# A change to a kernel

A Trainium2 kernel in Tile. Each change is traced through the code before it is run; then its result is given, and at the end why.

## The inputs

From the reference program:

~~~python
D_MODEL = 1024
BATCH = 1
SEQ = 512
DEPTH = 2
HEAD_DIM = 64
HEADS_PER_GROUP = 8
DILATION_GROUPS = ((128, 1), (512, 4), (2048, 16))
N_GROUPS = len(DILATION_GROUPS)
N_ATTN_HEADS = N_GROUPS * HEADS_PER_GROUP
QKV_WIDTH = N_ATTN_HEADS * HEAD_DIM
ATTN_OUT = HEADS_PER_GROUP * HEAD_DIM
CONV_WIDTH = D_MODEL
CONV_K = 3
D_FF = ((8 * D_MODEL // 3) + 127) // 128 * 128
IN_WIDTH = 3 * QKV_WIDTH + 3 * CONV_WIDTH + 2 * D_MODEL
NUM_BUCKETS = 32
MAX_DISTANCE = 2048
BLOCK = 128
N_SUB = 3
EPS = 1e-6
NEG_INF = -1e30
kernel_name = "hybrid_macaron_conv_dilated_attn"
_drawn_inputs = setup_inputs
def setup_inputs(seed: int = 0) -> dict:
    key = jax.random.key(seed)
    ks = jax.random.split(key, 16)
    f32 = jnp.float32
    def nrm(k, shape, fan_in):
        return jax.random.normal(k, shape, f32) * (fan_in ** -0.5)
    return {
        "x": jax.random.normal(ks[0], (BATCH, SEQ, D_MODEL), f32),
        "c": jax.random.normal(ks[1], (BATCH, D_MODEL), f32),
        "ada_w": nrm(ks[2], (DEPTH, D_MODEL, N_SUB * 3 * D_MODEL), D_MODEL),
        "ada_b": 0.02 * jax.random.normal(ks[3], (DEPTH, N_SUB * 3 * D_MODEL), f32),
        "norm_g": 1.0 + 0.05 * jax.random.normal(ks[4], (DEPTH, N_SUB, D_MODEL), f32),
        "ffn_w_gate": nrm(ks[5], (DEPTH, 2, D_MODEL, D_FF), D_MODEL),
        "ffn_w_up": nrm(ks[6], (DEPTH, 2, D_MODEL, D_FF), D_MODEL),
        "ffn_w_down": nrm(ks[7], (DEPTH, 2, D_FF, D_MODEL), D_FF),
        "w_in": nrm(ks[8], (DEPTH, D_MODEL, IN_WIDTH), D_MODEL),
        "conv_w": nrm(ks[9], (DEPTH, CONV_K, CONV_WIDTH), CONV_K),
        "w_conv_out": nrm(ks[10], (DEPTH, CONV_WIDTH, D_MODEL), CONV_WIDTH),
        "w_attn_out": nrm(ks[11], (DEPTH, ATTN_OUT, D_MODEL), ATTN_OUT),
        "w_o": nrm(ks[12], (DEPTH, D_MODEL, D_MODEL), D_MODEL),
        "rel_bias": 0.5 * jax.random.normal(ks[13], (NUM_BUCKETS, N_ATTN_HEADS), f32),
        "final_g": 1.0 + 0.05 * jax.random.normal(ks[14], (D_MODEL,), f32),
    }
def setup_inputs(seed=0):
    import zlib
    import numpy as np
    out = dict(_drawn_inputs(seed))
    spreads = {}
    factors = {}
    for name, (base, spread) in spreads.items():
        noise = np.random.default_rng([zlib.crc32(name.encode()), seed]).standard_normal(out[name].shape)
        drawn = base * np.exp(spread * noise) if base else spread * noise
        out[name] = __import__('jax').numpy.asarray(drawn.astype(out[name].dtype))
    for name, factor in factors.items():
        out[name] = (out[name] * factor).astype(out[name].dtype)
    return out
~~~

## The kernel

This version passes the check below.

~~~python
from contextlib import ExitStack
import numpy as np
import concourse.bass as bass
import concourse.tile as tile
from concourse import mybir
from concourse._compat import with_exitstack
from concourse.masks import make_identity
F32 = mybir.dt.float32
F32R = mybir.dt.float32r
AF = mybir.ActivationFunctionType
ALU = mybir.AluOpType
AX = mybir.AxisListType
P = 128
D = 1024
S = 512
NC = D // P
DEPTH = 2
DFF = 2816
QKV = 1536
EPS = 1e-6
NEG = -1e30
BUCKETS = 32
MAX_DISTANCE = 2048
DILATIONS = (1, 4, 16)
C_Q, C_K, C_V, C_B, C_C, C_H, C_GC, C_GA = 0, 1536, 3072, 4608, 5632, 6656, 7680, 8704
FF_PARTS = ((0, 6), (6, 12), (12, 16), (16, 19), (19, 22))
LAST = 3
YLEN = 384
N_R, N_F, RAWS = 36, 25, 4
AHEAD = 4
CONV_STEPS = (4, 8)
RATE_FIRST, RATE_FFN, RATE_MIX = 0.8, 0.4, 0.2
def bucket_rows():
    exact = BUCKETS // 2
    out = np.zeros((BUCKETS + 1, 3, YLEN), np.float32)
    for g, dil in enumerate(DILATIONS):
        for y in range(YLEN):
            delta = 255 - y
            if g == 0:
                ok, dist = 0 <= delta <= 128, delta
            elif g == 1:
                ok, dist = 0 <= delta <= 127, delta * 4
            else:
                ok, dist = 0 <= delta <= 127 and delta % 4 == 0, delta * 4
            if not ok:
                out[BUCKETS, g, y] = NEG
                continue
            d = np.maximum(np.array([dist]), 1).astype(np.float32)
            large = exact + (np.log(d / exact) / np.log(MAX_DISTANCE / exact) * (BUCKETS - exact)).astype(np.int32)
            large = np.minimum(large, BUCKETS - 1)
            out[int(np.where(dist < exact, dist, large)[0]), g, y] = 1.0
    return out.reshape(BUCKETS + 1, 3 * YLEN)
class Slots:
    def __init__(self, buf, n):
        self.buf, self.free = buf, list(range(n))
    def take(self, n=1):
        for i in self.free:
            if all(i + j in self.free for j in range(n)):
                for j in range(n):
                    self.free.remove(i + j)
                return Slot(self, i, n)
        raise ValueError("no slot is free")
class Slot:
    def __init__(self, home, i, n):
        self.home, self.i, self.n = home, i, n
        self.ap = home.buf[:, i] if n == 1 else home.buf[:, i:i + n].rearrange("p a b -> p (a b)")
    def give(self):
        self.home.free += range(self.i, self.i + self.n)
@with_exitstack
def trunk(ctx: ExitStack, tc: tile.TileContext, x, c, ada_w, ada_b, norm_g, ffn_w_gate, ffn_w_up, ffn_w_down,
          w_in, conv_w, w_conv_out, w_attn_out, w_o, rel_bias, final_g, buckets, out):
    nc = tc.nc
    V, A, T, G = nc.vector, nc.scalar, nc.tensor, nc.gpsimd
    const = ctx.enter_context(tc.tile_pool(name="const", bufs=1))
    wp = ctx.enter_context(tc.tile_pool(name="wp", bufs=3))
    sp = ctx.enter_context(tc.tile_pool(name="sp", bufs=2))
    ps = ctx.enter_context(tc.tile_pool(name="ps", bufs=1, space=bass.MemoryType.PSUM))
    dr = ctx.enter_context(tc.tile_pool(name="dr", bufs=1, space=bass.MemoryType.DRAM))
    R = Slots(const.tile([P, N_R, S], F32R, name="slots_r"), N_R)
    F = Slots(const.tile([P, N_F, S], F32, name="slots_f"), N_F)
    BANKS = {"mm": 4, "at": 2, "o": 2}
    def bank(tag):
        return ps.tile([P, S], F32, tag=tag, bufs=BANKS[tag], name=tag)
    turn = [0]
    def any_bank():
        turn[0] += 1
        return bank(("mm", "mm", "at", "mm", "mm", "o", "at", "o")[turn[0] % 8])
    def f(ap):
        return ap.bitcast(F32)
    def sub(out_, a, b):
        V.tensor_tensor(out_, a, b, op=ALU.subtract)
    attending = []
    modulating = {"gen": None, "rate": 0.0, "due": 0.0}
    now = [0]
    def tick():
        now[0] += 1
        if modulating["gen"] is not None:
            modulating["due"] += modulating["rate"]
            while modulating["due"] >= 1.0:
                modulating["due"] -= 1.0
                next(modulating["gen"], None)
        for s in list(attending):
            if s["at"] > now[0]:
                continue
            wait = next(s["gen"], None)
            if wait is None:
                attending.remove(s)
            elif wait:
                s["at"] = now[0] + wait
                return
    def finish_attending():
        while attending:
            tick()
    def modulate(*gens):
        def one_by_one():
            for rate, g in gens:
                modulating["rate"] = rate
                yield from g
        modulating.update(gen=one_by_one(), rate=1.0, due=0.0)
    def finish_modulating():
        for _ in modulating["gen"]:
            pass
    def load(*srcs):
        raw = wp.tile([P, 8, 2 * P], F32, tag="raw", bufs=RAWS, name="raw")
        col = 0
        for s in srcs:
            kc, n = s.shape[0] // P, s.shape[1]
            nc.sync.dma_start(raw[:, :kc, col:col + n], s.rearrange("(k p) m -> p k m", p=P))
            col += n
        return raw
    class Unit:
        def __init__(self, raw, kc, col):
            self.raw, self.kc, self.col = raw, kc, col
            self.parts = {}
        def split(self, part=None, eng=None):
            for i in range(-(-self.kc // 4)) if part is None else (part,):
                if i in self.parts:
                    continue
                n = min(4, self.kc - 4 * i)
                hi, lo = R.take(), R.take()
                src = self.raw[:, 4 * i:4 * i + n, self.col:self.col + P]
                hv, lv = (s.ap[:, :n * P].rearrange("p (k m) -> p k m", m=P) for s in (hi, lo))
                A.copy(hv, src)
                (eng or V).tensor_tensor(lv, src, f(hv), op=ALU.subtract)
                self.parts[i] = hi, lo
        def __call__(self, k):
            hi, lo = self.parts[k // 4]
            c_ = slice(k % 4 * P, k % 4 * P + P)
            return hi.ap[:, c_], lo.ap[:, c_]
        def give(self):
            for pair in self.parts.values():
                for s in pair:
                    s.give()
    def halves_of(raw, kc):
        return [Unit(raw, kc, 0), Unit(raw, kc, P)]
    count = [0]
    def step(dst, w, xs, cols, first, last, ticks=True):
        (hi, lo), (xh, xl) = w, xs
        T.matmul(dst, hi, xh[:, cols], start=first, stop=False)
        T.matmul(dst, hi, xl[:, cols], start=False, stop=False)
        T.matmul(dst, lo, xh[:, cols], start=False, stop=last)
        count[0] += 1
        if ticks and count[0] % 2 == 0:
            tick()
    ALL = slice(0, S)
    HALF = (slice(0, S // 2), slice(S // 2, S))
    def project(jobs, rhs, kc):
        for _, u in jobs:
            u.split()
        for k in range(kc):
            for dst, u in jobs:
                step(dst, u(k), rhs(k), ALL, k == 0, k == kc - 1)
        for _, u in jobs:
            u.give()
    ident = const.tile([P, P], F32, name="ident")
    make_identity(nc, ident)
    ones = const.tile([P, 1], F32, name="ones")
    G.memset(ones, 1.0)
    minus_half = const.tile([P, 4], F32, name="minus_half")
    G.memset(minus_half, -0.5)
    xT = const.tile([P, NC, S], F32, name="xT")
    hh = const.tile([P, NC, S], F32R, name="hh")
    hl = const.tile([P, NC, S], F32R, name="hl")
    def h(k):
        return hh[:, k], hl[:, k]
    vec = const.tile([P, 2 * 72 + 112], F32, name="vec")
    V_C, V_N, V_CW, V_F = 144, 152, 200, 248
    def rows(srcs, col):
        n = sum(s.shape[0] for s in srcs)
        st = sp.tile([P, P], F32, tag="rows", bufs=2, name="rows")
        at = 0
        for s in srcs:
            nc.scalar.dma_start(st[at:at + s.shape[0]], s)
            at += s.shape[0]
        def end():
            pt = bank("at")
            T.transpose(pt[:, :n], st[:n], ident[:n, :n])
            V.tensor_copy(vec[:, col:col + n], pt[:, :n])
        return end
    mods, ready = {}, set()
    def mod(l, s, j):
        if (l, s, j) not in mods:
            mods[l, s, j] = const.tile([P, NC], F32, name=f"mod{l}{s}{j}")
        return mods[l, s, j]
    def modulation_end(l, s, j, dst, src, k):
        n = dst.shape[1]
        b = l * 72 + s * 24 + j * 8 + k
        V.tensor_tensor(dst, src, vec[:, b:b + n], op=ALU.add)
        if j == 1:
            g = V_N + l * 24 + s * 8 + k
            V.scalar_tensor_tensor(dst, dst, 1.0, vec[:, g:g + n], op0=ALU.add, op1=ALU.mult)
        elif j == 2 and s != 1:
            V.tensor_scalar(dst, dst, 0.5, None, op0=ALU.mult)
    def weighted(acc, w, k):
        if k == 0:
            V.tensor_scalar(acc, w, cs[:, 0:1], None, op0=ALU.mult)
        else:
            V.scalar_tensor_tensor(acc, w, cs[:, k:k + 1], acc, op0=ALU.mult, op1=ALU.add)
    def partition_sums(acc):
        flat = F.take()
        V.transpose(flat.ap, acc)
        part = sp.tile([P, 16], F32, tag="part", bufs=2, name="part")
        V.tensor_reduce(part, flat.ap.rearrange("p (j i) -> p j i", i=32), op=ALU.add, axis=AX.X)
        flat.give()
        four = sp.tile([32, 4, 16], F32, tag="four", bufs=2, name="four")
        for a in range(4):
            G.tensor_copy(four[:, a], part[32 * a:32 * a + 32])
        one = sp.tile([32, 16], F32, tag="one", bufs=2, name="one")
        V.tensor_reduce(one, four.rearrange("p a j -> p j a"), op=ALU.add, axis=AX.X)
        dot = sp.tile([P, 4], F32, tag="dot", bufs=2, name="dot")
        for a in range(4):
            G.tensor_copy(dot[32 * a:32 * a + 32], one.rearrange("p (k a) -> p a k", a=4)[:, a])
        return dot
    def modulation(l, s, j):
        m = mod(l, s, j)
        ahead = []
        def fetch(n):
            if n < 2 * NC:
                w = F.take()
                col = s * 3 * D + j * D + n // NC * S
                nc.sync.dma_start(w.ap, ada_w[l, n % NC * P:(n % NC + 1) * P, col:col + S])
                ahead.append(w)
        for n in range(AHEAD):
            fetch(n)
        for half in range(2):
            acc_slot = F.take()
            acc = acc_slot.ap
            for k in range(NC):
                w = ahead.pop(0)
                weighted(acc, w.ap, k)
                w.give()
                fetch(half * NC + k + AHEAD)
                yield
            yield
            dot = partition_sums(acc)
            acc_slot.give()
            yield
            modulation_end(l, s, j, m[:, 4 * half:4 * half + 4], dot, 4 * half)
            if half:
                ready.add((l, s, j))
            yield
    def rstd_of(st, n, eng=V):
        w = sp.tile([P, 4, 4], F32, tag="rs", bufs=3, name="rs")
        ms, q, e = (w[:, k, :n] for k in range(3))
        eng.tensor_scalar(ms, st, 1.0 / D, EPS, op0=ALU.mult, op1=ALU.add)
        G.tensor_tensor(q, ms, minus_half[:, :n], op=ALU.pow)
        G.tensor_tensor(e, q, q, op=ALU.mult)
        G.tensor_tensor(e, e, ms, op=ALU.mult)
        G.tensor_scalar(e, e, -0.5, 1.5, op0=ALU.mult, op1=ALU.add)
        G.tensor_tensor(q, q, e, op=ALU.mult)
        return q
    def broadcast(q, n):
        rb = bank("at")
        for r in range(n):
            T.transpose(rb[:, r * P:(r + 1) * P], q[:, r:r + 1].to_broadcast([P, P]), ident)
        return rb
    def modulated(l, s, k, rb, cols):
        a, b = mods[l, s, 1][:, k:k + 1], mods[l, s, 0][:, k:k + 1]
        n = cols.stop - cols.start
        t, u = F.take(), F.take()
        V.tensor_tensor(t.ap[:, :n], xT[:, k, cols], rb[:, :n], op=ALU.mult)
        A.activation(hh[:, k, cols], t.ap[:, :n], AF.Identity, bias=b, scale=a)
        if k % 2:
            G.tensor_scalar(u.ap[:, :n], t.ap[:, :n], a, b, op0=ALU.mult, op1=ALU.add)
        else:
            A.activation(u.ap[:, :n], t.ap[:, :n], AF.Identity, bias=b, scale=a)
        sub(hl[:, k, cols], u.ap[:, :n], f(hh[:, k, cols]))
        t.give()
        u.give()
    def residual(m, acc, gate, cols=ALL):
        V.scalar_tensor_tensor(xT[:, m, cols], acc, gate[:, m:m + 1], xT[:, m, cols], op0=ALU.mult, op1=ALU.add)
    class Norm:
        def __init__(self, half):
            self.cols, self.sq = HALF[half], []
        def add(self, m):
            s = F.take()
            sq = s.ap[:, :S // 2]
            A.activation(sq, xT[:, m, self.cols], AF.Square)
            if 0 < m < NC - 2:
                acc = self.sq[0].ap[:, :S // 2]
                G.tensor_tensor(acc, acc, sq, op=ALU.add)
                s.give()
            else:
                self.sq.append(s)
        def rstd(self):
            st = bank("at")
            for r in range(2):
                for n, s in enumerate(self.sq):
                    T.matmul(st[:, r:r + 1], s.ap[:, r * P:(r + 1) * P], ones, start=n == 0, stop=n == len(self.sq) - 1)
            for s in self.sq:
                s.give()
            return rstd_of(st[:, :2], 2)
    class Last:
        def __init__(self, src):
            rows_ = src.rearrange("(k p) m -> p k m", p=P)
            raws = []
            for k, n in ((0, 2), (2, 1)):
                raw = wp.tile([P, 8, 2 * P], F32, tag="raw", bufs=RAWS, name="raw")
                raws.append(raw.rearrange("p a b -> p (a b)")[:, :n * D].rearrange("p (k m) -> p k m", k=n))
                nc.sync.dma_start(raws[-1], rows_[:, k:k + n])
            self.slots, self.units = [], []
            for m in range(0, NC, 2):
                mine = [R.take() for _ in range(3)]
                self.slots += mine
                third = mine[2].ap.rearrange("p (i t m) -> p i t m", i=2, t=2)
                for i in range(2):
                    v = mine[i].ap.rearrange("p (t k m) -> p t k m", t=2, k=2)
                    for raw, hi, lo in ((raws[0], v[:, 0], v[:, 1]),
                                        (raws[1], third[:, i, 0:1], third[:, i, 1:2])):
                        w = raw[:, :, (m + i) * P:(m + i + 1) * P]
                        A.copy(hi, w)
                        sub(lo, w, f(hi))
                    self.units.append(((v[:, 0, 0], v[:, 1, 0]), (v[:, 0, 1], v[:, 1, 1]),
                                       (third[:, i, 0], third[:, i, 1])))
        def __call__(self, m, k):
            return self.units[m][k]
        def give(self):
            for s in self.slots:
                s.give()
    def finish(src, rhs, gate, norms, hook, done=None):
        w = Last(src)
        for half in range(2):
            for j in range(4):
                pd = bank("o" if half else "mm")
                for i in range(2):
                    for k in range(LAST):
                        step(pd[:, HALF[i]], w(2 * j + i, k), rhs(k), HALF[half], k == 0, k == LAST - 1, ticks=False)
                if half:
                    hook(j)
                for m in (2 * j, 2 * j + 1):
                    residual(m, pd[:, HALF[m % 2]], gate, HALF[half])
                    norms[half].add(m)
                for m in (2 * j, 2 * j + 1):
                    if done:
                        done(m, half)
        w.give()
    def boundary(src, rhs, gate, l, s, units):
        norms = Norm(0), Norm(1)
        rb = {}
        def hook(j):
            if j == 0:
                rb["q"] = norms[0].rstd()
            elif j == 1:
                rb[0] = broadcast(rb["q"], 2)
            else:
                modulated(l, s, j - 2, rb[0], HALF[0])
        for u in units:
            u.split()
        finish(src, rhs, gate, norms, hook)
        dsts = [bank("mm") for _ in units]
        for half in range(2):
            for k in range(NC):
                if half or k > 1:
                    modulated(l, s, k, rb[half], HALF[half])
                for dst, u in zip(dsts, units):
                    step(dst[:, HALF[half]], u(k), h(k), HALF[half], k == 0, k == NC - 1, ticks=False)
                if not half and k == 0:
                    rb["q"] = norms[1].rstd()
                elif not half and k == 2:
                    rb[1] = broadcast(rb["q"], 2)
        for u in units:
            u.give()
        return dsts
    def down(src, rhs, kc, sub_layer):
        for j in range(4):
            raw = load(src[:, 2 * j * P:(2 * j + 2) * P])
            if j == 0:
                while sub_layer not in ready:
                    next(modulating["gen"])
            gate = mods[sub_layer]
            jobs = [(any_bank(), u) for u in halves_of(raw, kc)]
            project(jobs, rhs, kc)
            for i, (pd, _) in enumerate(jobs):
                residual(2 * j + i, pd, gate)
    def gate_up(l, i):
        held = {}
        def get(m):
            if m not in held:
                g, u = (halves_of(load(w[l, i][:, m * P:(m + 2) * P]), NC) for w in (ffn_w_gate, ffn_w_up))
                held[m], held[m + 1] = (g[0], u[0]), (g[1], u[1])
            return held.pop(m)
        get.held = held
        return get
    def ffn(l, i, get, first):
        acts = {}
        def swiglu(m, pg, pu):
            t = F.take()
            A.activation(t.ap, pg, AF.Silu)
            V.tensor_tensor(t.ap, t.ap, pu, op=ALU.mult)
            hi, lo = R.take(), R.take()
            A.copy(hi.ap, t.ap)
            sub(lo.ap, t.ap, f(hi.ap))
            t.give()
            acts[m] = hi, lo
        def up(part):
            for m in range(*part):
                if m < len(first):
                    pg, pu = first[m]
                else:
                    g, u = get(m)
                    pg, pu = any_bank(), any_bank()
                    project([(pg, g)], h, NC)
                    project([(pu, u)], h, NC)
                swiglu(m, pg, pu)
        def rhs(lo):
            return lambda k: (acts[lo + k][0].ap, acts[lo + k][1].ap)
        def down_part(part):
            lo, hi = part
            down(ffn_w_down[l, i][lo * P:hi * P], rhs(lo), hi - lo, (l, 2 * i, 2))
            for m in range(lo, hi):
                for s in acts.pop(m):
                    s.give()
        for part in FF_PARTS[:-2]:
            up(part)
            down_part(part)
        up(FF_PARTS[-2])
        up(FF_PARTS[-1])
        down_part(FF_PARTS[-2])
        lo, hi = FF_PARTS[-1]
        def give():
            for m in range(lo, hi):
                for s in acts.pop(m):
                    s.give()
        return ffn_w_down[l, i][lo * P:hi * P], rhs(lo), mods[l, 2 * i, 2], give
    def blocks(ap):
        return ap.rearrange("p (r b i) -> p r b i", r=4, b=4)
    def stored(ap, g):
        if g:
            return blocks(ap)
        return ap.rearrange("p (b r i) -> p r b i", r=4, b=4)
    def exchanged(dst, src):
        for a in range(4):
            for b in range(4):
                G.tensor_copy(dst[32 * b:32 * b + 32, a], src[32 * a:32 * a + 32, b])
    def attention_biases(hp):
        nat, sb0, sb = F.take(), F.take(), F.take()
        nv, b0 = (s.ap.rearrange("p (e y) -> p e y", e=2) for s in (nat, sb0))
        for r in range(4):
            nc.sync.dma_start(nv[32 * r:32 * r + 32], bass.AP(
                tensor=toe.tensor, offset=toe.offset + (2 * hp) * P * YLEN + r * (YLEN - 1) + 127,
                ap=[[4 * (YLEN - 1), 32], [P * YLEN, 2], [1, 256]]))
        for e in range(2):
            G.tensor_copy(b0[:, e].rearrange("p (k r i) -> p k r i", k=2, r=4),
                          nv[:, e].rearrange("p (k i r) -> p k r i", k=2, r=4))
        nat.give()
        bias = [b0]
        bv = sb.ap.rearrange("p (g e y) -> p g e y", g=2, e=2)
        for g in (1, 2):
            nc.sync.dma_start(bv[:, g - 1], bass.AP(
                tensor=toe.tensor, offset=toe.offset + (8 * g + 2 * hp) * P * YLEN + 255,
                ap=[[YLEN - 1, P], [P * YLEN, 2], [1, P]]))
            bias.append(bv[:, g - 1].rearrange("p e y -> p (e y)"))
        return bias, (sb0, sb)
    def attention(hp, box, outs):
        def has(*names):
            return all(n in box and now[0] >= box[n][0] + 4 for n in names)
        def columns(name):
            return sp.tile([P, 4, 2], F32, tag=name, bufs=2, name=name)
        bias, bias_slots = attention_biases(hp)
        mx = [columns(f"mx{g}") for g in range(3)]
        mx0 = columns("mx0x")
        lg = {}
        for g in range(3):
            while not has(("q", g), ("k", g)):
                yield 0
            qh, ql = (s.ap for s in box["q", g][1])
            kh, kl = (s.ap.rearrange("p (e k) -> p e k", e=2) for s in box["k", g][1])
            def scores(dst, qs, ks):
                T.matmul(dst, qh[:, qs], kh[:, :, ks], start=True, stop=False)
                T.matmul(dst, qh[:, qs], kl[:, :, ks], start=False, stop=False)
                T.matmul(dst, ql[:, qs], kh[:, :, ks], start=False, stop=True)
            for t in range(2 if g else 4):
                pd = bank("at")
                s = F.take()
                lg[g, t] = s
                if g:
                    for i in range(2):
                        qs = slice((2 * t + i) * P, (2 * t + i + 1) * P)
                        scores(pd[:, i * 256:(i + 1) * 256], qs, qs)
                    dst, src = (a.rearrange("p (r y) -> p r y", r=2) for a in (s.ap, pd))
                    b = bias[g][:, None, :].to_broadcast([P, 2, 256])
                    top, keys = mx[g][:, 2 * t:2 * t + 2].rearrange("p r e -> p (r e)"), P
                    n = S
                else:
                    keys = 2 * P if t else P
                    n = 2 * keys
                    scores(pd[:, :n], slice(t * P, (t + 1) * P), slice((t + 1) * P - keys, (t + 1) * P))
                    dst, src = (a[:, :n].rearrange("p (e y) -> p e y", e=2) for a in (s.ap, pd))
                    b = bias[0][:, :, 256 - keys:]
                    top = mx[0][:, t]
                V.scalar_tensor_tensor(dst, src, 0.125, b, op0=ALU.mult, op1=ALU.add)
                V.tensor_reduce(top, s.ap[:, :n].rearrange("p (a y) -> p a y", y=keys), op=ALU.max, axis=AX.X)
                yield 1
            for n in "qk":
                for s in box[n, g][1]:
                    s.give()
            if g == 0:
                exchanged(mx0, mx[0])
        for s in bias_slots:
            s.give()
        top, ng0 = columns("top"), columns("ng0")
        V.tensor_tensor(top, mx[1], mx[2], op=ALU.max)
        V.tensor_tensor(top, top, mx0, op=ALU.max)
        V.tensor_scalar(top, top, -1.0, None, op0=ALU.mult)
        exchanged(ng0, top)
        while not has(("v", 0)):
            yield 0
        vf = box["v", 0][1]
        pv = bank("at")
        for k in range(4):
            T.transpose(pv[:, k * P:(k + 1) * P], vf.ap[:, k * P:(k + 1) * P], ident)
        vh, vl = R.take(), R.take()
        A.copy(vh.ap, pv)
        sub(vl.ap, pv, f(vh.ap))
        vf.give()
        yield 1
        while not has(("v", 1), ("v", 2)):
            yield 0
        def values(g, kb):
            if g == 0:
                return (s.ap[:, kb * P:kb * P + P] for s in (vh, vl))
            c_ = kb % 2 * 256 + hp % 2 * P
            return (s.ap[:, c_:c_ + P] for s in box["v", g][1][kb // 2])
        sums = [columns(f"sm{g}") for g in range(3)]
        sums0 = columns("sm0x")
        po = [bank("o"), bank("o")]
        first = [True, True]
        def exps(g, t):
            if g:
                todo = [(lg[g, t].ap[:, i * P:(i + 1) * P], 2 * t + i // 2, i % 2) for i in range(4)]
            else:
                todo = []
                for b in ((0, 1), (2,), (3,), ())[t]:
                    n = 2 * P if b else P
                    todo += [(lg[0, b].ap[:, e * n:(e + 1) * n], b, e) for e in range(2)]
            mine = top if g else ng0
            for ap, k, e in todo:
                A.activation(ap, ap, AF.Exp, bias=mine[:, k, e:e + 1], accum_out=sums[g][:, k, e:e + 1])
        def probs_t(g, t):
            pt = bank("at")
            n = S
            if g:
                for i in range(4):
                    T.transpose(pt[:, i * P:(i + 1) * P], lg[g, t].ap[:, i * P:(i + 1) * P], ident)
                lg.pop((g, t)).give()
            else:
                nb = 2 if t < 3 else 1
                n = nb * 256
                p5 = pt[:, :n].rearrange("p (r e b i) -> p e b r i", r=4, e=2, b=nb)
                for e in range(2):
                    own = lg[0, t].ap[:, e * 256 + 128:e * 256 + 256] if t else lg[0, 0].ap[:, e * P:(e + 1) * P]
                    T.transpose(p5[:, e, 0], own, ident)
                    if nb == 2:
                        T.transpose(p5[:, e, 1], lg[0, t + 1].ap[:, e * 256:e * 256 + 128], ident)
                lg.pop((0, t)).give()
            th, tl = R.take(), R.take()
            A.copy(th.ap[:, :n], pt[:, :n])
            sub(tl.ap[:, :n], pt[:, :n], f(th.ap[:, :n]))
            return th, tl
        def weigh(g, t, probs):
            th, tl = (s.ap for s in probs)
            def add(bk, dst, kb, ph, pl):
                vh, vl = values(g, kb)
                for a, b in ((vh, ph), (vh, pl), (vl, ph)):
                    T.matmul(dst, a, b, start=first[bk], stop=True, skip_group_check=True)
                    first[bk] = False
            for i in range(2):
                if g:
                    c_ = slice(i * 256, (i + 1) * 256)
                    add(t, po[t][:, c_], 2 * t + i, th[:, c_], tl[:, c_])
                else:
                    n = 64 if t < 3 else 32
                    c_ = slice(i * 4 * n, (i + 1) * 4 * n)
                    dst = po[i].rearrange("p (a q) -> p a q", a=4)[:, :, 32 * t:32 * t + n]
                    add(i, dst, t, *(a[:, c_].rearrange("p (a q) -> p a q", a=4) for a in (th, tl)))
            for s in probs:
                s.give()
        items = [(g, t) for g in (1, 2) for t in range(2)] + [(0, t) for t in range(4)]
        probs = {}
        for i in range(len(items) + 2):
            if i < len(items):
                exps(*items[i])
            if 0 <= i - 1 < len(items):
                probs[i - 1] = probs_t(*items[i - 1])
            if i >= 2:
                weigh(*items[i - 2], probs.pop(i - 2))
            yield 1
            if i == len(items) - 1:
                exchanged(sums0, sums[0])
        spent = [vh, vl]
        if hp % 2:
            spent += [s for g in (1, 2) for pair in box["v", g][1] for s in pair]
        for s in spent:
            s.give()
        V.tensor_tensor(sums[1], sums[1], sums[2], op=ALU.add)
        V.tensor_tensor(sums[1], sums[1], sums0, op=ALU.add)
        V.reciprocal(sums[1], sums[1])
        wide = F.take()
        V.tensor_copy(wide.ap.rearrange("p (a i) -> p a i", a=8),
                      sums[1].rearrange("p r e -> p (r e)")[:, :, None].to_broadcast([P, 8, 64]))
        yield 2
        pi = bank("at")
        for k in range(4):
            T.transpose(pi[:, k * P:(k + 1) * P], wide.ap[:, k * P:(k + 1) * P], ident)
        wide.give()
        o = F.take()
        A.copy(o.ap, pi)
        for e in range(2):
            hs = slice(64 * e, 64 * e + 64)
            for t in range(2):
                ov = o.ap[hs, 256 * t:256 * t + 256].rearrange("p (r q) -> p r q", r=2)
                V.tensor_tensor(ov, ov, po[t][hs].rearrange("p (r e q) -> p r e q", r=2, e=2)[:, :, e], op=ALU.mult)
        outs[hp] = o
        yield 1
    def proj(u, tag="mm"):
        pd = bank(tag)
        project([(pd, u)], h, NC)
        return pd
    def qk_columns(hp):
        return [(n, g, c_ + g * 512 + hp * P) for g in range(3) for n, c_ in (("q", C_Q), ("k", C_K))]
    def w_units(l, *cols):
        return halves_of(load(*(w_in[l][:, c_:c_ + P] for c_ in cols)), NC)[:len(cols)]
    def w_pair(w, m, kc=NC):
        return halves_of(load(w[:, m * P:(m + 2) * P]), kc)
    def mixer_first(l):
        cols = qk_columns(0)
        return w_units(l, cols[0][2], cols[1][2]) + w_units(l, cols[2][2], cols[3][2])
    def mixer(l, first):
        outs = {}
        conv = []
        space = R.take(8)
        padded = Slots(R.buf[:, space.i:space.i + 8], 8)
        for i in range(8):
            hs = slice(64, P) if i % 2 == 0 else slice(0, 64)
            G.memset(f(padded.buf[hs, i]), 0.0)
        def deliver(box, n, g, pd):
            if n == "v":
                s = F.take()
                A.copy(stored(s.ap, g), blocks(pd))
                box[n, g] = now[0], s
                return
            if n == "q":
                hi, lo = R.take(), R.take()
                A.copy(stored(hi.ap, g), blocks(pd))
                sub(stored(lo.ap, g), blocks(pd), f(stored(hi.ap, g)))
                box[n, g] = now[0], (hi, lo)
                return
            hi, lo = padded.take(2), padded.take(2)
            for e in range(2):
                hs = slice(64 * e, 64 * e + 64)
                dh, dl = (stored(s.ap[hs, e * S:(e + 1) * S], g) for s in (hi, lo))
                src = blocks(pd[hs])
                A.copy(dh, src)
                sub(dl, src, f(dh))
            box[n, g] = now[0], (hi, lo)
        def conv_pair(m):
            uu = []
            for i, u in enumerate(w_pair(w_in[l], C_C // P + m)):
                pd = proj(u)
                s = F.take()
                A.copy(s.ap, pd)
                uu.append(s)
                yield
            for i, u in enumerate(w_pair(w_in[l], C_H // P + m)):
                pd = proj(u)
                s, y = uu[i], F.take()
                V.tensor_tensor(s.ap, s.ap, pd, op=ALU.mult)
                u4, y4 = (a.ap.rearrange("p (r i) -> p r i", r=4) for a in (s, y))
                w = [vec[:, v:v + 1] for v in (V_CW + l * 24 + t * 8 + m + i for t in range(3))]
                V.tensor_scalar(y.ap, s.ap, w[2], None, op0=ALU.mult)
                def tap(o, a, t):
                    V.scalar_tensor_tensor(o, a, w[t], o, op0=ALU.mult, op1=ALU.add)
                tap(y4[:, 1:4], u4[:, 0:3], 1)
                tap(y4[:, 0, 1:], u4[:, 3, :-1], 1)
                tap(y4[:, 2:4], u4[:, 0:2], 0)
                tap(y4[:, 0:2, 1:], u4[:, 2:4, :-1], 0)
                s.give()
                conv.append(y)
                yield
            for i, u in enumerate(w_pair(w_in[l], C_B // P + m)):
                pd = proj(u)
                V.tensor_tensor(conv[m + i].ap, conv[m + i].ap, pd, op=ALU.mult)
                yield
        def values_turned(g, hp):
            raw = load(w_in[l][:, C_V + g * 512 + hp * P:C_V + g * 512 + (hp + 2) * P])
            banks = [bank("mm"), bank("mm")]
            for k in range(NC):
                if k % 2 == 0:
                    hi, lo = R.take(), R.take()
                    src = raw[:, k:k + 2].rearrange("p k m -> p (k m)")
                    A.copy(hi.ap, src)
                    sub(lo.ap, src, f(hi.ap))
                wh, wl = (s.ap[:, k % 2 * 256:k % 2 * 256 + 256] for s in (hi, lo))
                for r in range(4):
                    xh, xl = (a[:, r * P:(r + 1) * P] for a in h(k))
                    dst = banks[r // 2][:, HALF[r % 2]]
                    for n, (a, b) in enumerate(((xh, wh), (xl, wh), (xh, wl))):
                        T.matmul(dst, a, b, start=k == 0 and r % 2 == 0 and n == 0, stop=True, skip_group_check=True)
                tick()
                if k % 2:
                    hi.give()
                    lo.give()
            got = []
            for pd in banks:
                hi, lo = R.take(), R.take()
                A.copy(hi.ap, pd)
                sub(lo.ap, pd, f(hi.ap))
                got.append((hi, lo))
            for i in range(2):
                boxes[hp + i]["v", g] = now[0], got
        boxes = [{} for _ in range(4)]
        convs = (None for m in range(0, NC, 2) for _ in conv_pair(m))
        for hp in range(4):
            box = boxes[hp]
            attending.append({"gen": attention(hp, box, outs), "at": 0})
            cols = qk_columns(hp)
            done = 0
            if hp == 0:
                for (n, g, _), pd in zip(cols, first):
                    deliver(box, n, g, pd)
                done = len(first)
            for j in range(done, len(cols), 2):
                for (n, g, _), u in zip(cols[j:j + 2], w_units(l, *(c_[2] for c_ in cols[j:j + 2]))):
                    deliver(box, n, g, proj(u, "o" if hp == 0 else "mm"))
            if hp % 2 == 0:
                for i, u in enumerate(w_pair(w_in[l], C_V // P + hp)):
                    deliver(boxes[hp + i], "v", 0, proj(u))
                for g in (1, 2):
                    values_turned(g, hp)
            for _ in range(CONV_STEPS[hp % 2]):
                next(convs)
        def gates(col, m):
            got = []
            for u in w_pair(w_in[l], col // P + m):
                pd = proj(u)
                s = F.take()
                A.activation(s.ap, pd, AF.Sigmoid)
                got.append(s)
            return got
        def split(s):
            hi, lo = R.take(), R.take()
            A.copy(hi.ap, s.ap)
            sub(lo.ap, s.ap, f(hi.ap))
            s.give()
            return hi, lo
        y = gates(C_GC, 0)
        finish_attending()
        space.give()
        zz = [split(s) for s in conv]
        for m in range(0, NC, 2):
            if m:
                y += gates(C_GC, m)
            for i, u in enumerate(w_pair(w_conv_out[l], m)):
                pd = any_bank()
                project([(pd, u)], lambda k: (zz[k][0].ap, zz[k][1].ap), NC)
                V.tensor_tensor(y[m + i].ap, y[m + i].ap, pd, op=ALU.mult)
        for pair in zz:
            for s in pair:
                s.give()
        oo = [split(outs[hp]) for hp in range(4)]
        merged = []
        for m in range(0, NC, 2):
            ga = gates(C_GA, m)
            for i, u in enumerate(w_pair(w_attn_out[l], m, 4)):
                pd = any_bank()
                project([(pd, u)], lambda k: (oo[k][0].ap, oo[k][1].ap), 4)
                g, t = ga[i], y[m + i]
                V.tensor_tensor(g.ap, g.ap, pd, op=ALU.mult)
                V.tensor_tensor(t.ap, t.ap, g.ap, op=ALU.add)
                g.give()
                merged.append(split(t))
        for pair in oo:
            for s in pair:
                s.give()
        def rhs(k):
            return merged[k][0].ap, merged[k][1].ap
        n = NC - LAST
        down(w_o[l][:n * P], rhs, n, (l, 1, 2))
        for k in range(n):
            for s in merged[k]:
                s.give()
        def give():
            for k in range(n, NC):
                for s in merged[k]:
                    s.give()
        return w_o[l][n * P:], lambda k: rhs(n + k), mods[l, 1, 2], give
    toe = dr.tile([24, P, YLEN], F32, name="toe")
    def bias_rows():
        tab = sp.tile([BUCKETS + 1, 24], F32, tag="tab", bufs=1, name="tab")
        V.memset(tab[BUCKETS:], 1.0)
        nc.sync.dma_start(tab[:BUCKETS], rel_bias)
        for g in range(3):
            bk, row = F.take(), F.take()
            nc.sync.dma_start(bk.ap[:BUCKETS + 1, :YLEN], buckets[:, g * YLEN:(g + 1) * YLEN])
            yield
            pt = bank("at")
            T.matmul(pt[:8, :YLEN], tab[:, 8 * g:8 * g + 8], bk.ap[:BUCKETS + 1, :YLEN], start=True, stop=True)
            bk.give()
            V.tensor_copy(row.ap[:8, :YLEN], pt[:8, :YLEN])
            yield
            nc.sync.dma_start(toe[8 * g:8 * g + 8], row.ap[:8, None, :YLEN].to_broadcast([8, P, YLEN]))
            row.give()
            yield
    x_rows = x[0].rearrange("(i r) d -> r i d", r=4)
    o_rows = out[0].rearrange("(i r) d -> r i d", r=4)
    warm = const.tile([P, 1], F32, name="warm")
    A.activation(warm, ones, AF.Silu)
    xin = [F.take(2) for _ in range(4)]
    for r in range(2):
        nc.sync.dma_start(xin[r].ap, x_rows[r])
    c_rows = rows([c.rearrange("b (k p) -> (b k) p", p=P), norm_g.rearrange("l s (k p) -> (l s k) p", p=P),
          conv_w.rearrange("l t (k p) -> (l t k) p", p=P), final_g.rearrange("(k p) -> k p", p=P)], V_C)
    for r in range(2, 4):
        nc.sync.dma_start(xin[r].ap, x_rows[r])
    b_rows = rows([ada_b[0].rearrange("(k p) -> k p", p=P)], 0)
    cs = const.tile([P, NC], F32, name="cs")
    ada_in = {}
    def ada_load(k):
        s = F.take(4)
        v = s.ap.rearrange("p (k m) -> p k m", k=NC)
        for j in range(2):
            col = (1 - j) * D + k * P
            nc.sync.dma_start(v[:, :, j * P:(j + 1) * P],
                              ada_w[0][:, col:col + P].rearrange("(k p) m -> p k m", p=P))
        ada_in[k] = s, v
    early = {}
    def early_load(w, m, *parts):
        if (w.name, m) not in early:
            early[w.name, m] = wp.tile([P, 8, 2 * P], F32, tag="raw", bufs=RAWS, name="raw")
        raw = early[w.name, m]
        for k in parts:
            src = w[0, 0][k * P:(k + 4) * P, m * P:(m + 2) * P]
            nc.sync.dma_start(raw[:, k:k + 4], src.rearrange("(k p) m -> p k m", p=P))
        return halves_of(raw, NC)
    ada_load(0)
    early_load(ffn_w_gate, 0, 0)
    early_load(ffn_w_up, 0, 0)
    ada_load(1)
    g0, u0 = early_load(ffn_w_gate, 0, 4), early_load(ffn_w_up, 0, 4)
    ssq = const.tile([P, 4], F32, name="ssq")
    q = []
    for r in range(4):
        A.activation(hl[:, 0:2].rearrange("p a b -> p (a b)"), xin[r].ap, AF.Square, accum_out=ssq[:, r:r + 1])
        q.append(rstd_of(ssq[:, r:r + 1], 1, G))
        for g in range(2):
            pt = bank("mm")
            for k in range(4):
                T.transpose(pt[:, k * P:(k + 1) * P], xin[r].ap[:, (4 * g + k) * P:(4 * g + k + 1) * P], ident)
            dst, src = xT[:, 4 * g:4 * g + 4, r * P:(r + 1) * P], pt.rearrange("p (k i) -> p k i", k=4)
            if g:
                A.copy(dst, src)
            else:
                V.tensor_copy(dst, src)
        xin[r].give()
        if r == 1:
            c_rows()
            A.activation(cs, vec[:, V_C:V_C + NC], AF.Silu)
            b_rows()
    rb = bank("at")
    for r in range(4):
        T.transpose(rb[:, r * P:(r + 1) * P], q[r].to_broadcast([P, P]), ident)
    rbs = F.take()
    A.copy(rbs.ap, rb)
    ada_load(2)
    banks = [bank("mm") for _ in range(4)] + [bank("o") for _ in range(2)]
    units = [g0[0], u0[0], g0[1], u0[1]]
    sc, sh = mod(0, 0, 1), mod(0, 0, 0)
    LAG = 3
    def prepare(k):
        s, v = ada_in.pop(k)
        acc = F.take()
        pair = [acc.ap[:, :256], acc.ap[:, 256:]]
        for j in range(NC):
            a = pair[j % 2]
            if j < 2:
                V.tensor_scalar(a, v[:, j], cs[:, j:j + 1], None, op0=ALU.mult)
            else:
                weighted(a, v[:, j], j)
        s.give()
        V.tensor_tensor(pair[0], pair[0], pair[1], op=ALU.add)
        pm = bank("at")
        for j in range(2):
            T.matmul(pm[:, j:j + 1], acc.ap[:, j * P:(j + 1) * P], ones, start=True, stop=True)
        acc.give()
        modulation_end(0, 0, 1, sc[:, k:k + 1], pm[:, 0:1], k)
        modulation_end(0, 0, 0, sh[:, k:k + 1], pm[:, 1:2], k)
        t, u = F.take(), F.take()
        (V if k else G).tensor_tensor(t.ap, xT[:, k], rbs.ap, op=ALU.mult)
        A.activation(hh[:, k], t.ap, AF.Identity, bias=sh[:, k:k + 1], scale=sc[:, k:k + 1])
        A.activation(u.ap, t.ap, AF.Identity, bias=sh[:, k:k + 1], scale=sc[:, k:k + 1])
        G.tensor_tensor(hl[:, k], u.ap, f(hh[:, k]), op=ALU.subtract)
        t.give()
        u.give()
    prepare(0)
    for u in units:
        u.split(0, G)
    for k in range(NC + LAG):
        if k + 1 < NC:
            prepare(k + 1)
        if k == 0:
            for u in units:
                u.split(1, V)
            g2 = early_load(ffn_w_gate, 2, 0, 4)
            u2 = early_load(ffn_w_up, 2, 0, 4)
        elif k == 1:
            units += [g2[0], u2[0]]
            for u, eng in zip(units[4:], (V, G)):
                u.split(0, eng)
                u.split(1, eng)
        if k + 3 < NC:
            ada_load(k + 3)
        for group, kk in ((slice(0, 4), k), (slice(4, 6), k - LAG)):
            if not 0 <= kk < NC:
                continue
            for part in range(3):
                for dst, u in zip(banks[group], units[group]):
                    T.matmul(dst, u(kk)[part == 1], h(kk)[part == 2], start=kk == 0 and part == 0,
                             stop=kk == NC - 1 and part == 2)
    rbs.give()
    for u in units:
        u.give()
    get = gate_up(0, 0)
    get.held[3] = g2[1], u2[1]
    first = list(zip(banks[0::2], banks[1::2]))
    rows([ada_b[1].rearrange("(k p) -> k p", p=P)], 72)()
    for l in range(DEPTH):
        gens = [(RATE_FIRST, modulation(l, 0, 2))] if l == 0 else []
        modulate(*gens, *((RATE_FFN, g) for g in [modulation(l, 1, 1), modulation(l, 1, 0),
                                                    *([bias_rows()] if l == 0 else []), modulation(l, 1, 2)]))
        src, rhs, gate, give = ffn(l, 0, get, first)
        finish_modulating()
        banks = boundary(src, rhs, gate, l, 1, mixer_first(l))
        give()
        modulate(*((RATE_MIX, modulation(l, 2, j)) for j in (1, 0)))
        src, rhs, gate, give = mixer(l, banks)
        finish_modulating()
        get = gate_up(l, 1)
        banks = boundary(src, rhs, gate, l, 2, [u for m in range(2) for u in get(m)])
        give()
        gens = [(RATE_FFN, modulation(l + 1, 0, j)) for j in (1, 0, 2)] if l + 1 < DEPTH else []
        modulate((RATE_FFN, modulation(l, 2, 2)), *gens)
        src, rhs, gate, give = ffn(l, 1, get, [banks[0:2], banks[2:4]])
        finish_modulating()
        if l + 1 < DEPTH:
            get = gate_up(l + 1, 0)
            banks = boundary(src, rhs, gate, l + 1, 0, [u for m in range(2) for u in get(m)])
            give()
            first = [banks[0:2], banks[2:4]]
    norms = Norm(0), Norm(1)
    scaled = {}
    q = {}
    def done(m, half):
        s = scaled.setdefault(m, F.take() if not half else None)
        V.tensor_scalar(s.ap[:, HALF[half]], xT[:, m, HALF[half]], vec[:, V_F + m:V_F + m + 1], None, op0=ALU.mult)
    def row_block(r, rs):
        ot = F.take(2)
        for g in range(2):
            pt = bank("mm")
            for k in range(4):
                T.transpose(pt[:, k * P:(k + 1) * P], scaled[4 * g + k].ap[:, r * P:(r + 1) * P], ident)
            if g:
                V.tensor_scalar(ot.ap[:, S:], pt, rs, None, op0=ALU.mult)
            else:
                A.mul(ot.ap[:, :S], pt, rs)
        nc.sync.dma_start(o_rows[r], ot.ap)
        ot.give()
    def hook(j):
        if j == 0:
            q[0] = norms[0].rstd()
        elif j > 1:
            row_block(j - 2, q[0][:, j - 2:j - 1])
    finish(src, rhs, gate, norms, hook, done)
    q[1] = norms[1].rstd()
    for r in range(2):
        row_block(2 + r, q[1][:, r:r + 1])
_INS = ["x", "c", "ada_w", "ada_b", "norm_g", "ffn_w_gate", "ffn_w_up", "ffn_w_down", "w_in", "conv_w",
        "w_conv_out", "w_attn_out", "w_o", "rel_bias", "final_g"]
def kernel(**inputs):
    import concourse.bacc as bacc
    from concourse.bass_utils import run_bass_kernel_spmd
    nc = bacc.Bacc("TRN2", target_bir_lowering=False, num_devices=1)
    arrays, args = {}, []
    for name in [*_INS, "buckets"]:
        a = bucket_rows() if name == "buckets" else np.ascontiguousarray(inputs[name])
        arrays[f"in_{name}_dram"] = a
        args.append(nc.dram_tensor(f"in_{name}_dram", a.shape, mybir.dt.from_np(a.dtype), kind="ExternalInput").ap())
    args.append(nc.dram_tensor("out_0_dram", (1, S, D), F32, kind="ExternalOutput").ap())
    with tile.TileContext(nc) as tc:
        trunk(tc, *args)
    r = run_bass_kernel_spmd(nc, [arrays], core_ids=[0])
    return r.results[0]["out_0_dram"]
~~~

## The check

Each version is built for the chip and then run in the instruction-level simulator with its race detector on. The run must end, and the outputs must be finite and agree with the reference within bounds. A version can fail by a data race, a semaphore race, a deadlock, NaN or inf, wrong values, a read of memory that it has not written, or a refusal by the build. The simulator fills memory that was never written with NaN and refuses most reads of bytes that still belong to an earlier tile. Tile gives a tile its slot at its first write; tiles of one tag take their slots in the order in which the code first writes them, while other ready work may be reordered; a deadlock over slots is found when the kernel is built. The race detector takes semaphore waits and drains, with what follows from them, as order. Queue order serves between TensorE's matmuls and transposes, except in the row-tile case below; on another engine it does not order a compute instruction's write after an earlier compute instruction's read, whatever the distance. It also counts as data races, when nothing orders them, two engines on one PSUM bank and 32-partition quadrant, reads included; two matmuls from different row tiles of one tiling mode into one bank and quadrant; and two Pool instructions in which different Q7 cores both read or both write the same 16 partitions, the cores being counted from each operand's start partition. A wait on an engine's compute instruction covers its earlier compute instructions. Most reads of SBUF or PSUM bytes last written under another tensor's name are refused, padding included.

## Change 1, to the kernel above

~~~diff
--- before.py
+++ after.py
@@ -26,7 +26,7 @@
 FF_PARTS = ((0, 6), (6, 12), (12, 16), (16, 19), (19, 22))
 LAST = 3
 YLEN = 384
-N_R, N_F, RAWS = 36, 25, 4
+N_R, N_F, RAWS = 36, 27, 4
 AHEAD = 4
 CONV_STEPS = (4, 8)
 RATE_FIRST, RATE_FFN, RATE_MIX = 0.8, 0.4, 0.2
~~~

### Trace

1. The diff has one hunk. `N_R, N_F, RAWS = 36, 25, 4` becomes `36, 27, 4`. It alters the size of the `slots_f` tile and the free list of `F`. It touches no PSUM bank, semaphore, pool tag or engine operand directly. `N_R` and `RAWS` keep their values.

2. Where the constant is used: `F = Slots(const.tile([P, N_F, S], F32, name="slots_f"), N_F)`. Per partition the tile was 25 × 512 × 4 = 51,200 bytes and is now 27 × 2,048 = 55,296, a growth of 4,096. The list becomes `list(range(27))`, so indices 0 to 26 match the tile's middle dimension and no slot lies out of bounds.

3. Does the changed free list alter who gets which slot? `take` scans `self.free` in list order, and `give` appends at the end. First trips: `xin = [F.take(2) for _ in range(4)]` takes 0-1, 2-3, 4-5 and 6-7. Then `ada_load(0)` and `ada_load(1)` take four each, 8-11 and 12-15. Both versions agree here. Later takes reach 25 and 26 before recycled indices, so reuse is shifted. Every slot is still a slice of one named tile, with dependencies tracked from its accesses, and each user writes its slot before reading it. For example, `fetch` loads `w.ap` by DMA before `weighted` reads it. Runs such as `F.take(4)` and the final `F.take(2)` need adjacent free indices. Two more indices leave more room in total, though the order is reshuffled. No failure shows from this side.

4. Is there room for 4,096 more bytes? The total is large, so it is added up, taking small tiles as padded to 32 bytes. In `const`:
   - `slots_r`: 36 × 2,048 = 73,728.
   - `slots_f`: 55,296, giving 129,024.
   - `xT`, `hh` and `hl`: 3 × 16,384 = 49,152, giving 178,176.
   - `ident`: 512, giving 178,688.
   - `vec`: (144 + 112) × 4 = 1,024, giving 179,712.
   - `mod{l}{s}{j}`: 2 × 3 × 3 = 18 tiles of 32, 576, giving 180,288.
   - `ones`, `minus_half`, `warm`, `cs` and `ssq`: 5 × 32 = 160, giving 180,448.

5. In `wp` the only tag is `raw`: 8 × 256 × 4 = 8,192 bytes in `RAWS` = 4 slots, 32,768. Running total 213,216.

6. In `sp`:
   - `rows`: 2 × 512 = 1,024.
   - `part`: 2 × 64 = 128.
   - `four`: 2 × 256 = 512.
   - `one`: 2 × 64 = 128.
   - `dot`: 2 × 32 = 64.
   - `rs`: 3 × 64 = 192.
   - Ten `columns` tags (`mx0`, `mx1`, `mx2`, `mx0x`, `top`, `ng0`, `sm0`, `sm1`, `sm2`, `sm0x`): 10 × 2 × 32 = 640.
   - `tab`: 96.

   These sum to 2,784, so the kernel needs 216,000 bytes per partition.

7. What is the limit? The Trainium skill's page "SBUF — State Buffer" gives 224 KiB active per partition on trn2, less a 16 KiB carveout for DMA descriptors, leaving about 208 KiB. In bytes that is 229,376 − 16,384 = 212,992. The version before the change needs 211,904 and fits with 1,088 to spare, consistent with its passing. The changed version needs 216,000, which is 3,008 over.

8. Can any of these tiles share space over time? `const`, `wp` and `sp` are all entered on the same `ExitStack` and stay open until `trunk` returns. The large `const` tiles are written early and used throughout, each under its own name. `R` and `F` are single tiles whose slots are recycled inside the code, so their footprint never shrinks. `dr` is DRAM and `ps` is PSUM, so neither relieves SBUF.

9. Does the padding assumption decide it? Dropping all 18 modulation tiles and every `sp` tag would remove 3,360 bytes, but these are real and needed: even their unpadded bytes, with `dot` at 16 and `minus_half` at 16, trim only about 200 from the sum. The excess of 3,008 survives. One added slot of 2,048 would already exceed the 1,088 spare.

10. The new slots cause no ordering, index or initialisation fault. The space total is the deciding fact and holds on every schedule, before any instruction runs: allocation should run out of SBUF at build time. The remaining doubt is the exact usable size, which the page gives as approximate. The forecast is a refusal by the build for lack of space.

Verdict before the run: the build refuses it (chance of passing: 6 in 100).

### Result

The version was refused by the build.

~~~text
ValueError: Not enough space for pool "wp" with 32 kb per partition, max_allocated=0 in MemoryType.SB. There was 31.625 kb per partition left
  Pool allocated at kernel.py:75
  line 1009, in kernel: trunk(tc, *args)
~~~

## Trying a fix

Step 7 found the overrun. The message places it at pool `wp`: 32 kb asked, 31.625 left, before `sp` claims its share. A repair must free about 3 KiB more while keeping 27 F slots; one fewer `raw` buffer gives 8,192 bytes, and no code point needs four.

~~~diff
--- before.py
+++ after.py
@@ -27,5 +27,5 @@
 LAST = 3
 YLEN = 384
-N_R, N_F, RAWS = 36, 27, 4
+N_R, N_F, RAWS = 36, 27, 3
 AHEAD = 4
 CONV_STEPS = (4, 8)
~~~

`wp` now asks 24,576 of 32,384 bytes, leaving 7,808 for the 2,784 of `sp`. The risk is a slot deadlock. In program order at most two `raw` tiles are live: gate with up, the two of `mixer_first`, the two of `Last`, or `g2` with `u2` after the first pair is split. The reshuffled `F` still yields every run of four in the prologue, and the last pairs have at least fifteen free slots. A pass is likely. Chance of passing: 93 in 100.

The patched version passed the check.

The patched version passed, so 27 F slots build and run in the simulator once `wp` holds three `raw` tiles; it was not run on a chip. The pass bears out that lack of space was the fault and that no slot deadlock follows. The patch cures the fault for the check, shrinking the footprint and keeping the whole change. It gives up the fourth buffer, and with it some room to load weights ahead.

## Why change 1 failed

The rule is that each pool must fit in the bytes per partition that the pools before it leave, as the build's message shows. `const`, `wp` and `sp` stay open together, so nothing is shared over time. Before the change 31.625 + 4 = 35.625 KiB, or 36,480 bytes, were left for `wp`. After its 32,768 bytes 3,712 remained, against the 2,784 of `sp`: a margin of 928 bytes protected the line.

On a chip. The build refuses this version, so no program exists and nothing reaches a chip.

The trace in hindsight. Step 7 decides it: the sums of steps 4 to 6 are set against the limit. Three numbers need correcting. In step 7, "1,088 to spare" becomes 928 by the message's remainder (36,480 − 32,768 − 2,784), and "3,008 over" becomes 3,168; step 9 repeats both figures. In step 9, "about 200" is 120: 88 from `ones`, `warm`, `minus_half` and `ssq`, and 32 from the two `dot` buffers. None changes the outcome.

By the printed shapes `const` leaves about 32,544 of 212,992 bytes, where the message gives 32,384; the 160-byte gap has no source in the printed lines, and the page's figure is approximate. The sums ran through `sp`, yet `const` and `wp` alone, 213,216 bytes, already pass 212,992, and the refusal comes at `wp`. The patched version ran the reshuffled slot reuse of step 3 with 27 slots and passed, as that step expected.

To carry over. When a change enlarges an SBUF tile or adds buffers to a tag, multiply the growth out in bytes per partition and add up every pool that is open at the same time against the usable size. Here 4,096 bytes exceeded a margin of about 1 KiB.
